# Two-layer transformer trunk: feed-forward stages, softmax attention and gated linear attention

A Trainium2 kernel in raw Bass, and a series of changes to it. Each change is traced through the code, then its result is given.

Each of `L = 2` layers runs a feed-forward stage, a mixing stage with attention, and a second feed-forward stage over `SEQ = 256` tokens held as `T = 2` tiles in `x`. The `sp` queue streams weight units into three slots `w_raw[s]`; the scalar engine copies each unit into `w_hi[s]`, the vector engine puts the remainder into `w_lo[s]`, and the tensor engine sums three products of high and low parts in PSUM. In the mixing stage `sp` and the scalar, vector and tensor engines walk the same list, `PLAN`, each picking out its own entries. Order between engines comes from counted semaphores, where `Signal.at(layer, n)` gives the count to await, and order inside one engine comes from such counts or from `chain.link`, which waits for the linked instruction itself. After the last layer the vector engine writes the normalised result into `xn`, and `sp` sends it to `out`.

## The inputs

The reference program's inputs, by name, type and shape:

~~~text
x: float32 [1, 256, 1024]
c: float32 [1, 1024]
ada_w: float32 [2, 1024, 9216]
ada_b: float32 [2, 9216]
norm1: float32 [2, 1024]
ffn1_w_in: float32 [2, 1024, 5632]
ffn1_w_out: float32 [2, 2816, 1024]
norm_mix: float32 [2, 1024]
mix_w_in: float32 [2, 1024, 6416]
attn_sinks: float32 [2, 16]
gla_w_gate: float32 [2, 16, 512]
gla_b_gate: float32 [2, 512]
gla_out_norm: float32 [2, 256]
mix_w_out: float32 [2, 1024, 1024]
norm2: float32 [2, 1024]
ffn2_w_in: float32 [2, 1024, 5632]
ffn2_w_out: float32 [2, 2816, 1024]
final_norm: float32 [1024]
~~~

## The kernel

This version passes the check below. Parts that the changes do not touch are left out, as marked.

~~~python
from contextlib import ExitStack
import concourse.bass as bass
from concourse import mybir
F32 = mybir.dt.float32
F32R = mybir.dt.float32r
I32 = mybir.dt.int32
ALU = mybir.AluOpType
ACT = mybir.ActivationFunctionType
AX_X = mybir.AxisListType.X
P = 128
L = 2
D = 1024
KD = D // P
SEQ = 256
T = SEQ // P
D_FF = 2816
FC = 256
NJ = D_FF // FC
HEADS, DH, GROUP = 16, 64, 8
GH, DK, DV, RANK = 4, 128, 256, 16
CH = 16
NC = P // CH
EPS = 1e-6
MASKED = -1e30
RSQRT_SEED = float(0x5F3759DF)
UNIT = 2048
KA = 4
QKV0 = RANK + 2 * 128
N_CHUNK = 13
MIX_UNITS = 2 * N_CHUNK + KD // 2
NS = 3
MQ = MIX_UNITS // NS
FFN_UNITS = (NJ, NJ, NJ - 1)
NSEQ = [2 * n + MQ for n in FFN_UNITS]
ADA_W = 3 * D
C_VB0, C_LKV, C_Q, C_VB1, C_KB, C_QB, C_R, C_GB, C_GA = 0, 1, 2, 4, 5, 6, 7, 9, 11
TRANSPOSED = (C_KB, C_QB, C_Q, C_Q + 1)
def mix_width(u):
    return KA * QKV0 if u // 2 == C_LKV else UNIT
HEAD_ORDER = [0, 1, 2, 3, 8, 9, 10, 11, 4, 5, 6, 7, 12, 13, 14, 15]
ADA_AT = ((0, 0), (2, 2), (4, 4), (6, 7), (9, 9), (11, 12), (14, 15), (17, 18))
SPLIT_FIRST = (5, 11, 22)
def mix_plan():
    steps = {
        4: [("gate_z",)], 5: [("gate_log",)], 11: [("gate_exp",), ("ks_diff", 0)], 12: [("k_turn",), ("ks_mul", 0)],
        13: [("q_exp",), ("state",)], 18: [("lin_rms", 0)],
        22: [("lin_norm", 0), ("lin_rms", 1), ("lin_norm", 1)],
    }
    for r in range(4):
        for at, what in ((14, "a"), (15, "o")):
            steps.setdefault(at + 2 * r, []).append((what, r))
        if r:
            steps.setdefault(12 + 2 * r, []).append(("ks_diff", r))
            steps.setdefault(13 + 2 * r, []).append(("ks_mul", r))
    for i in range(HEADS + 2):
        steps.setdefault(6 + i, []).insert(0, ("head", i))
    steps[20].append(("att_norm", 0))
    steps[24] = [("att_norm", 1)]
    split_lo = {u: [("split_lo", u + NS - 1)] for u in range(22)}
    split_lo[22] = [("split_lo", 24), ("split_lo", 25)]
    split_lo.update({23: [("split_lo", 26)], 24: [], 25: [("split_lo", 27), ("split_lo", 28)]})
    plan = []
    for u in range(2 * N_CHUNK):
        plan.append(("unit", u))
        late = u in (11, 13)
        if u == 22:
            plan.append(("split_hi", u + NS))
        if u in SPLIT_FIRST:
            plan += split_lo[u]
        if u % 2 and late:
            plan.append(("evac", u // 2))
        plan += steps.get(u, [])
        if u % 2 and not late:
            plan.append(("evac", u // 2))
        if u not in SPLIT_FIRST and u < 23:
            plan += split_lo[u]
        for k, (two, third) in enumerate(ADA_AT):
            plan += [("ada", k, (0, 1))] * (u == two) + [("ada", k, (2,))] * (u == third)
        if u != 22:
            plan.append(("split_hi", u + NS))
        if u >= 23:
            plan += split_lo[u]
    plan.insert(plan.index(("unit", 2 * N_CHUNK - 1)) + 1, ("merge", 0))
    plan.append(("merge", 1))
    return plan
PLAN = mix_plan()
class Signal:
    def __init__(self, sem, per_layer, before=0, by=1):
        self.sem, self.per_layer, self.before, self.by = sem, per_layer, before, by
    def at(self, layer, n):
        return layer * (self.per_layer * self.by) + (n + self.before) * self.by
class Chain:
# ... lines 93 to 98 left out
    def leave(self):
        assert self.n == self.per_layer, (self.n, self.per_layer)
        self.start, self.n = L * self.per_layer + self.before, 0
    def link(self, ins):
        self.n += 1
        ins.then_inc(self.sem, 1)
        self.engine.wait_ge(self.sem, self.start + self.n)
NEWTON_THREES = (3.0, 12.0, 768.0)
NEWTON_SCALE = 2.0 ** 26
ACT_CHAIN, DVE_CHAIN = 2, 106
def trunk(nc, x_in, cond_in, stream0, stream1, stream2, w_last, ada_first, ada_w, ada_bias, gains, sinks, gate_w, gate_b,
          gla_gain, final_gain, out):
    w_stream = (stream0, stream1, stream2)
    with ExitStack() as ctx:
        def sb(name, shape, dt=F32):
            return ctx.enter_context(nc.sbuf_tensor(name, shape, dt))
        def signal(name, per_layer, before=0, by=1):
            return Signal(ctx.enter_context(nc.semaphore(name)), per_layer, before, by)
# ... lines 117 to 141 left out
        with ExitStack() as ffn_ctx:
            silu_g = ffn_ctx.enter_context(nc.sbuf_tensor("silu_g", [P, T, FC], F32))
            hidden = ffn_ctx.enter_context(nc.sbuf_tensor("hidden", [P, T, FC], F32))
            hid_hi = ffn_ctx.enter_context(nc.sbuf_tensor("hid_hi", [P, 2, SEQ], F32R))
            hid_lo = ffn_ctx.enter_context(nc.sbuf_tensor("hid_lo", [P, 2, SEQ], F32R))
            last_raw = ffn_ctx.enter_context(nc.sbuf_tensor("last_raw", [P, UNIT], F32))
            last_hi = ffn_ctx.enter_context(nc.sbuf_tensor("last_hi", [P, UNIT], F32R))
            last_lo = ffn_ctx.enter_context(nc.sbuf_tensor("last_lo", [P, UNIT], F32R))
        with ExitStack() as first_ctx:
            ada_stage = [first_ctx.enter_context(nc.sbuf_tensor(f"ada_stage{k}", [P, 2 * D], F32)) for k in range(KD)]
            diag = [first_ctx.enter_context(nc.sbuf_tensor(f"diag{t}", [P, P], F32)) for t in range(T)]
# ... lines 153 to 178 left out
        ps = ctx.enter_context(nc.psum_tensor("ps", [P, 8, 512], F32))
        SUMS, HID, Y = 3, 2, 4
        SCORES, TURNED, LIN = 4, 5, 6
        HID_PARTS = NJ + 2
# ... lines 183 to 204 left out
        act_chain = ctx.enter_context(nc.semaphore("act_chain"))
# ... lines 206 to 231 left out
        dve_chain = ctx.enter_context(nc.semaphore("dve_chain"))
# ... lines 233 to 267 left out
        MADE = 9
        CONSTS = 4
        def bank_of(c):
            return 2 * (c % 2)
        def flat(ap):
            return ap.rearrange("p a b -> p (a b)")
        def chunk_done(engine, layer, c):
            u = 2 * c + 1
            engine.wait_ge(used[u % NS].sem, used[u % NS].at(layer, q0[MIX][u % NS] + u // NS + 1))
        def hid_no(f, j, t=1):
            if isinstance(j, int) and j == 0:
# ... lines 279 to 282 left out
        def hid_bank(j, t):
            return ps[:, 1 if (j, t) == (0, 0) else HID, :].rearrange("p (k i) -> p k i", k=2)[:, :, t * P:(t + 1) * P]
        def half_of(buf, t, half):
            return buf[:, half * KA:(half + 1) * KA, t * P:(t + 1) * P]
        def as_tiles(ap):
            return ap.rearrange("p (k i) -> p k i", i=P)
        block = ctx.enter_context(nc.Block())
        @block.sync
        def _(sp):
            sp.dma_start(cond[:, :], cond_in).then_inc(const_in.sem, 16)
            sp.dma_start(gain_cols[:, :, :], gains).then_inc(const_in.sem, 16)
            sp.dma_start(x[:, :, :], x_in).then_inc(const_in.sem, 16)
            sp.wait_ge(first_cleared.sem, 1)
            sp.dma_start(ada_acc[0:1, 1:3, :], ada_bias[0:1, 1:3, :]).then_inc(const_in.sem, 16)
            for k in range(KD):
                sp.dma_start(ada_stage[k][:, :], ada_first[k]).then_inc(stage_in[k].sem, 16)
            def load(s, layer, q, width=UNIT):
                sp.wait_ge(lo_done[s].sem, lo_done[s].at(layer, q))
                sp.dma_start(w_raw[s][:, 0:width],
                             w_stream[s][bass.ds(layer * NSEQ[s] + q, 1)].rearrange("a p n -> p (a n)")[:, 0:width])\
                    .then_inc(raw_in[s].sem, 16)
            def load_ada(layer, n):
                sp.wait_ge(ada_used.sem, ada_used.at(layer, n))
                sp.dma_start(ada_raw[:, :], ada_w[bass.ds(layer * (3 * KD) + n, 1)].rearrange("a p n -> p (a n)"))\
                    .then_inc(ada_in.sem, 16)
            def ffn(layer, stage):
                q = q0[stage]
                for s in range(NS):
                    load(s, layer, q[s])
                load(0, layer, q[0] + 1)
                load(1, layer, q[1] + 1)
                load_ada(layer, stage * KD)
                with sp.Fori(1, KD) as j:
                    load(0, layer, q[0] + 1 + j)
                    load(1, layer, q[1] + 1 + j)
                    load(2, layer, q[2] + j)
                    load_ada(layer, stage * KD + j)
                sp.dma_start(last_raw[:, :], w_last[bass.ds(layer * 2 + ffn_no[stage], 1)]
                             .rearrange("a p n -> p (a n)")).then_inc(last_in.sem, 16)
                with sp.Fori(KD, NJ - 1) as j:
                    load(0, layer, q[0] + 1 + j)
                    load(1, layer, q[1] + 1 + j)
                    load(2, layer, q[2] + j)
            with sp.Fori(0, L) as layer:
                ffn(layer, FFN1)
                for dst, src in ((sink_rows, sinks), (gate_weight, gate_w), (gate_bias, gate_b), (gla_gain_row, gla_gain)):
                    sp.dma_start(dst[:, :], src[bass.ds(layer, 1)].rearrange("a p n -> p (a n)"))\
                        .then_inc(layer_in.sem, 16)
                for u in range(2 * NS - 1):
                    load(u % NS, layer, q0[MIX][u % NS] + u // NS, mix_width(u))
                load_ada(layer, MIX * KD)
                for what, *arg in PLAN:
                    if what == "split_lo" and arg[0] + NS < MIX_UNITS:
                        u = arg[0] + NS
                        load(u % NS, layer, q0[MIX][u % NS] + u // NS)
                    elif what == "ada" and 2 in arg[1] and arg[0] + 1 < KD:
                        load_ada(layer, MIX * KD + arg[0] + 1)
                ffn(layer, FFN2)
            for s in (0, 1):
                load(s, L, 0)
            sp.wait_ge(ada_used.sem, ada_used.at(L, 0))
            sp.dma_start(ada_raw[:, 0:D], final_gain).then_inc(const_in.sem, 16)
            for t in range(T):
                for half in range(2):
                    cols = slice(half * D // 2, (half + 1) * D // 2)
                    sp.wait_ge(final_done.sem, 2 * t + half + 1)
                    sp.dma_start(out[t * P:(t + 1) * P, cols], xn[:, t, cols]).then_inc(out_sent.sem, 16)
            sp.wait_ge(out_sent.sem, 2 * T * 16)
        @block.gpsimd
        def _(pool):
            def seed(n):
                pool.memset(ada_acc[:, :, :], 0.0).then_inc(acc_cleared.sem, 1)
                pool.wait_ge(acc_cleared.sem, n)
                for m in range(3):
                    pool.dma_start(ada_acc[0:1, m, :], ada_bias[n:n + 1, m, :]).then_inc(seeded[m].sem, 16)
            pool.memset(ident[:, :], 0.0).then_inc(made.sem, 1)
            pool.memset(ones[:, :], 1.0).then_inc(made.sem, 1)
            pool.memset(att_mask[:, :], 0.0).then_inc(made.sem, 1)
            pool.memset(gla_mask[:, :], 1.0).then_inc(made.sem, 1)
            pool.wait_ge(made.sem, 4)
            pool.affine_select(out=ident[:, :], in_=ident[:, :], compare_op=ALU.not_equal, fill=1.0, base=0,
                               pattern=[[-1, P]], channel_multiplier=1).then_inc(made.sem, 1)
            pool.affine_select(out=att_mask[:, 0:P], in_=att_mask[:, 0:P], compare_op=ALU.is_gt, fill=MASKED,
                               base=0, pattern=[[1, P]], channel_multiplier=-1).then_inc(made.sem, 1)
            for i in (1, 2):
                pool.affine_select(out=att_mask[:, i * P:(i + 1) * P], in_=att_mask[:, i * P:(i + 1) * P],
                                   compare_op=ALU.is_ge, fill=MASKED, base=0, pattern=[[-1, P]],
                                   channel_multiplier=1).then_inc(made.sem, 1)
            pool.affine_select(out=gla_mask[:, :], in_=gla_mask[:, :], compare_op=ALU.is_ge, fill=0.0, base=0,
                               pattern=[[1, P]], channel_multiplier=-1).then_inc(made.sem, 1)
            pool.wait_ge(stage_used.sem, KD)
            pool.memset(k_scaled[:, :, :, :], 0.0).then_inc(keys_cleared.sem, 1)
            for n in range(3 * L):
                if (n - 1) % 3 == MIX:
                    layer = n // 3
                    for half in range(2):
                        pool.wait_ge(th_used.sem, th_used.at(layer, C_GB + half - C_R + 1))
                        for t in range(T):
                            part = w_gates[:, t, half * 512:(half + 1) * 512].rearrange("p (h v) -> p h v", v=DV)
                            last = pool.tensor_tensor(part, part, gla_gain_row[:, :].rearrange("p (a v) -> p a v", a=1)
                                                      .broadcast_to([P, 512 // DV, DV]), ALU.mult)
                        last.then_inc(gain_done.sem, 1)
                pool.wait_ge(cols_sum.sem, cols_sum.at(0, n))
                seed(n + 1)
        @block.scalar
        def _(act):
            chain = Chain(act, act_chain, ACT_CHAIN)
            def split_hi(s, layer, q, width=UNIT):
                act.wait_ge(raw_in[s].sem, raw_in[s].at(layer, q + 1))
                act.wait_ge(used[s].sem, used[s].at(layer, q))
                act.activation(w_hi[s][:, 0:width], w_raw[s][:, 0:width], ACT.Copy).then_inc(hi_done[s].sem, 1)
            def square(layer, n, t):
                act.wait_ge(x_ready.sem, x_ready.at(layer, (n - 1) * T + t + 1))
                act.activation(xn[:, t, :], x[:, t, :], ACT.Square, accum_out=sum_sq[:, t:t + 1])\
                    .then_inc(squared.sem, 1)
            def prepare(layer, n, t):
                act.wait_ge(x_tr.sem, x_tr.at(layer, (n * T + t) * 2 + 2))
                act.wait_ge(mods_ready.sem, mods_ready.at(layer, n))
                for half, mod in enumerate((h_mod_dve, h_mod_act)):
                    for k in range(KA + 2 * half, KA + 2 * half + 2):
                        last = act.activation(xn[:, t, k * P:(k + 1) * P],
                                              ps[:, 2 * t + 1, (k - KA) * P:(k - KA + 1) * P], ACT.Identity,
                                              bias=mod_shift[:, k:k + 1], scale=mod_scale[:, k:k + 1])
                    if half == 1:
                        last.then_inc(h_mod_act.sem, 1)
                    act.wait_ge(mod.sem, mod.at(layer, n * T + t + 1))
                    act.activation(half_of(h_hi, t, half), as_tiles(xn[:, t, half * 512:(half + 1) * 512]), ACT.Copy)\
                        .then_inc(h_hi_done.sem, 1)
            def gate_half(layer, stage, half):
                act.wait_ge(gate_sum.sem, gate_sum.at(layer, 2 * stage + half + 1))
                act.activation(gate_row[:, half * 512:(half + 1) * 512], ps[:, SUMS, :], ACT.Copy,
                               scale=1.0 if stage == MIX else 0.5).then_inc(gate_row_done.sem, 1)
            def ffn(layer, stage):
                q, f = q0[stage], ffn_no[stage]
                def hid_part(j):
                    act.wait_ge(hid_tr.sem, hid_tr.at(layer, hid_no(f, j)))
                    act.wait_ge(used[2].sem, used[2].at(layer, q[2] + j))
                    act.activation(flat(hid_hi[:, :, :]), ps[:, HID, :], ACT.Copy).then_inc(hid_hi_done.sem, 1)
                def hid_tile(j, t):
                    act.wait_ge(hid_tr.sem, hid_tr.at(layer, hid_no(f, j, t)))
                    if j and t == 0:
                        act.wait_ge(down_t0.sem, down_t0.at(layer, f + 1))
                    elif j:
                        act.wait_ge(used[2].sem, used[2].at(layer, q[2] + NJ - 1))
                    act.activation(hid_hi[:, :, t * P:(t + 1) * P], hid_bank(j, t), ACT.Copy)\
                        .then_inc(hid_hi_done.sem, 1)
                def silu(j, t, first=False):
                    if t == 0:
                        act.wait_ge(gu0_done.sem, gu0_done.at(layer, f * NJ + j + 1))
                    else:
                        act.wait_ge(used[1].sem, used[1].at(layer, q[1] + j + 1))
                    if not first:
                        act.wait_ge(hidden_done.sem, hidden_done.at(layer, (f * NJ + j) * T + t + 1 - T))
                    act.activation(silu_g[:, t, :], ps[:, t, 0:FC], ACT.Silu).then_inc(silu_done.sem, 1)
                split_hi(2, layer, q[2])
                square(layer, stage, 1)
                silu(0, 0, first=True)
                hid_tile(0, 0)
                prepare(layer, stage, 1)
                act.wait_ge(raw_in[0].sem, raw_in[0].at(layer, q[0] + 2))
                act.wait_ge(used[0].sem, used[0].at(layer, q[0] + 1))
                for half, done in enumerate((half_hi_done, hi_done[0])):
                    cols = slice(half * UNIT // 2, (half + 1) * UNIT // 2)
                    act.activation(w_hi[0][:, cols], w_raw[0][:, cols], ACT.Copy).then_inc(done.sem, 1)
                silu(0, 1, first=True)
                split_hi(1, layer, q[1] + 1)
                def step(j):
                    split_hi(0, layer, q[0] + j + 1)
                    for t in range(T):
                        silu(j, t)
                    split_hi(1, layer, q[1] + j + 1)
                    split_hi(2, layer, q[2] + j)
                hid_tile(0, 1)
                step(1)
                with act.Fori(2, NJ - 1) as j:
                    hid_part(j - 1)
                    step(j)
                act.wait_ge(last_in.sem, last_in.at(layer, f + 1))
                act.activation(last_hi[:, :], last_raw[:, :], ACT.Copy).then_inc(last_hi_done.sem, 1)
                gate_half(layer, stage, 0)
                hid_part(NJ - 2)
                split_hi(0, layer, q[0] + NJ)
                for t in range(T):
                    silu(NJ - 1, t)
                split_hi(1, layer, q[1] + NJ)
                hid_tile(NJ - 1, 0)
                gate_half(layer, stage, 1)
                square(layer, stage + 1, 0)
                hid_tile(NJ - 1, 1)
                if stage == FFN1:
                    split_hi(2, layer, q[2] + NJ - 1, mix_width(2))
                prepare(layer, stage + 1, 0)
            def mix(layer):
                square(layer, MIX, 1)
                prepare(layer, MIX, 1)
                for what, *arg in PLAN:
                    if what == "split_hi":
                        u = arg[0]
                        split_hi(u % NS, layer, q0[MIX][u % NS] + u // NS, mix_width(u))
                    elif what == "evac":
                        c, b = arg[0], bank_of(arg[0])
                        if c == C_QB:
                            continue
                        chunk_done(act, layer, c)
                        if c == C_LKV:
                            act.activation(lr_t[0:RANK], ps[0:RANK, b, 0:SEQ], ACT.Copy)
                            act.activation(k_t[:, :], ps[:, b, SEQ:2 * SEQ], ACT.Copy)
                            act.activation(flat(v_att[:, :, :]), ps[:, b + 1, 0:SEQ], ACT.Copy).then_inc(evac_act.sem, 1)
                        elif c == C_KB:
                            act.activation(flat(kb_t[:, :, :]), flat(ps[:, b:b + 2, :]), ACT.Copy)\
# ... lines 493 to 497 left out
                        elif c in (C_VB0, C_VB1):
                            o = 0 if c == C_VB0 else 512
                            act.activation(vb[:, :, o:o + 512], ps[:, b:b + 2, :], ACT.Copy).then_inc(evac_act.sem, 1)
                        else:
                            n = c - C_R
                            if n:
                                act.wait_ge(th_used.sem, th_used.at(layer, n))
                            else:
                                act.wait_ge(q_ready.sem, q_ready.at(layer, 1))
# ... lines 507 to 522 left out
                    elif what == "k_turn":
                        act.wait_ge(k_state_tr.sem, k_state_tr.at(layer, 1))
                        act.activation(k_state_t[:, :], ps[:, LIN, :], ACT.Copy).then_inc(k_state_t_done.sem, 1)
                    elif what == "state":
                        act.wait_ge(state_mm.sem, state_mm.at(layer, 1))
                        act.activation(state[:, :], flat(ps[:, LIN:LIN + 2, :]), ACT.Copy).then_inc(state_done.sem, 1)
                    elif what == "ks_diff":
                        act.wait_ge(ks_diff.sem, ks_diff.at(layer, arg[0] + 1))
# ... lines 531 to 546 left out
                    elif what == "head":
# ... lines 548 to 555 left out
                        if 2 <= i:
                            h = HEAD_ORDER[i - 2]
                            act.wait_ge(turned.sem, turned.at(layer, i))
                            act.activation(xn[:, :, h * DH:(h + 1) * DH],
                                           ps[:, TURNED, 3 * P:4 * P].rearrange("p (t d) -> p t d", t=T),
                                           ACT.Copy).then_inc(att_out.sem, 1)
                        if 1 <= i <= HEADS:
                            act.wait_ge(turned.sem, turned.at(layer, i))
# ... lines 564 to 593 left out
                ffn(layer, FFN2)
            chain.leave()
            square(L, 0, 1)
        @block.vector
        def _(dve):
            chain = Chain(dve, dve_chain, DVE_CHAIN)
            def split_lo(s, layer, q, width=UNIT):
                dve.wait_ge(hi_done[s].sem, hi_done[s].at(layer, q + 1))
                dve.tensor_tensor(w_lo[s][:, 0:width], w_raw[s][:, 0:width], w_hi[s][:, 0:width].bitcast(F32),
                                  ALU.subtract)\
                    .then_inc(lo_done[s].sem, 1)
            def rsqrt(y, v, tmp, sums, width):
                chain.link(dve.tensor_scalar(v, sums, 1.0 / width, EPS, ALU.mult, ALU.add))
                chain.link(dve.tensor_scalar(y.bitcast(I32), v.bitcast(I32), -0.5, RSQRT_SEED, ALU.mult, ALU.add))
                for n in range(3):
                    chain.link(dve.scalar_tensor_tensor(out=tmp, in0=y, scalar=-0.5, in1=y, op0=ALU.mult, op1=ALU.mult))
                    chain.link(dve.tensor_tensor(tmp, tmp, v, ALU.mult))
                    last = dve.scalar_tensor_tensor(out=y, in0=tmp, scalar=1.5, in1=y, op0=ALU.add, op1=ALU.mult)
                    if n < 2:
                        chain.link(last)
                return last
            def norm(layer, n, t):
                v, y = newton[:, 0, t:t + 1], rstd[:, t:t + 1]
                r = newton[:, 1, t:t + 1]
                dve.wait_ge(squared.sem, squared.at(layer, n * T + t + 1))
                chain.link(dve.tensor_scalar(v, sum_sq[:, t:t + 1], NEWTON_SCALE / D, NEWTON_SCALE * EPS,
                                             ALU.mult, ALU.add))
                chain.link(dve.tensor_scalar(y.bitcast(I32), v.bitcast(I32), -0.5, RSQRT_SEED - 2.0 ** 31,
                                             ALU.mult, ALU.add))
                for three in NEWTON_THREES:
                    chain.link(dve.scalar_tensor_tensor(out=r, in0=y, scalar=y, in1=v, op0=ALU.mult, op1=ALU.mult))
                    chain.link(dve.scalar_tensor_tensor(out=y, in0=r, scalar=three, in1=y, op0=ALU.subtract,
                                                        op1=ALU.mult))
            def norm_diag(layer, n, t):
                norm(layer, n, t)
                dve.tensor_scalar(diag[t][:, :], ident[:, :], rstd[:, t:t + 1], None, ALU.mult)\
                    .then_inc(diag_done.sem, 1)
            def modulate(layer, n, t):
                dve.wait_ge(mods_ready.sem, mods_ready.at(layer, n))
                dve.wait_ge(x_tr.sem, x_tr.at(layer, (n * T + t) * 2 + 1))
                for k in range(KA):
                    last = dve.tensor_scalar(xn[:, t, k * P:(k + 1) * P], ps[:, 2 * t, k * P:(k + 1) * P],
                                             mod_scale[:, k:k + 1], mod_shift[:, k:k + 1], ALU.mult, ALU.add)
                last.then_inc(h_mod_dve.sem, 1)
            def second_part(layer, n, t, half):
                dve.wait_ge(h_hi_done.sem, h_hi_done.at(layer, (n * T + t) * 2 + half + 1))
                dve.tensor_tensor(half_of(h_lo, t, half), as_tiles(xn[:, t, half * 512:(half + 1) * 512]),
                                  half_of(h_hi, t, half).bitcast(F32), ALU.subtract).then_inc(h_ready.sem, 1)
            def prepare(layer, n, t):
                modulate(layer, n, t)
                for half in range(2):
                    second_part(layer, n, t, half)
            def gate_y(layer, stage, t):
                if t == 0:
                    dve.wait_ge(gate_row_done.sem, gate_row_done.at(layer, 2 * stage + 2))
                    dve.wait_ge(y0_done.sem, y0_done.at(layer, stage + 1))
                elif stage == MIX:
                    dve.wait_ge(used[2].sem, used[2].at(layer, q0[MIX][2] + MQ))
                else:
                    dve.wait_ge(last_used.sem, last_used.at(layer, ffn_no[stage] + 1))
                chain.link(dve.tensor_tensor(xn[:, t, :], flat(ps[:, Y + 2 * t:Y + 2 * t + 2, :]), gate_row[:, :],
                                             ALU.mult))
            def add_to_x(t):
                dve.tensor_tensor(x[:, t, :], x[:, t, :], xn[:, t, :], ALU.add).then_inc(x_ready.sem, 1)
            def next_stage(layer, stage):
                take_mods(layer, stage, layer * 3 + (stage + 1))
                modulate(layer, stage + 1, 0)
                second_part(layer, stage + 1, 0, 0)
                gate_y(layer, stage, 1)
                second_part(layer, stage + 1, 0, 1)
                add_to_x(1)
            def add_ada(layer, stage, k, vectors=(0, 1, 2)):
                n = stage * KD + k
                dve.wait_ge(ada_in.sem, ada_in.at(layer, n + 1))
                dve.wait_ge(ada_used.sem, ada_used.at(layer, n))
                col = cond[:, k:k + 1] if isinstance(k, int) else cond[:, bass.ds(k, 1)]
                for m in vectors:
                    last = dve.scalar_tensor_tensor(out=ada_acc[:, m, :], in0=ada_raw[:, m * D:(m + 1) * D], scalar=col,
                                                    in1=ada_acc[:, m, :], op0=ALU.mult, op1=ALU.add)
                if 2 in vectors:
                    last.then_inc(ada_used.sem, 1)
            def take_mods(layer, stage, n_gain):
                dve.wait_ge(cols_sum.sem, cols_sum.at(layer, stage + 1))
                dve.tensor_copy(mod_shift[:, :], ps[:, SUMS, 0:KD])
                gain = gain_cols[:, n_gain:n_gain + 1, :] if isinstance(n_gain, int) else gain_cols[:, bass.ds(n_gain, 1), :]
                dve.scalar_tensor_tensor(out=mod_scale[:, :], in0=ps[:, SUMS, KD:2 * KD], scalar=1.0,
                                         in1=flat(gain), op0=ALU.add, op1=ALU.mult).then_inc(mods_ready.sem, 1)
            def ffn(layer, stage):
                q, f = q0[stage], ffn_no[stage]
                def hid_part(j):
                    dve.wait_ge(hid_hi_done.sem, hid_hi_done.at(layer, hid_no(f, j)))
                    dve.tensor_tensor(flat(hid_lo[:, :, :]), ps[:, HID, :], flat(hid_hi[:, :, :]).bitcast(F32),
                                      ALU.subtract).then_inc(hid_ready.sem, 1)
                def hid_tile(j, t):
                    dve.wait_ge(hid_hi_done.sem, hid_hi_done.at(layer, hid_no(f, j, t)))
                    rows = (slice(None), slice(None), slice(t * P, (t + 1) * P))
                    dve.tensor_tensor(hid_lo[rows], hid_bank(j, t), hid_hi[rows].bitcast(F32), ALU.subtract)\
                        .then_inc(hid_ready.sem, 1)
                def gated(j, t):
                    dve.wait_ge(silu_done.sem, silu_done.at(layer, (f * NJ + j) * T + t + 1))
                    dve.tensor_tensor(hidden[:, t, :], silu_g[:, t, :], ps[:, t, FC:2 * FC], ALU.mult)\
                        .then_inc(hidden_done.sem, 1)
# ... lines 696 to 708 left out
                for half in range(2):
                    if half == 0:
                        dve.wait_ge(half_hi_done.sem, half_hi_done.at(layer, f + 1))
                    else:
                        dve.wait_ge(hi_done[0].sem, hi_done[0].at(layer, q[0] + 2))
                    cols = slice(half * UNIT // 2, (half + 1) * UNIT // 2)
                    last = dve.tensor_tensor(w_lo[0][:, cols], w_raw[0][:, cols], w_hi[0][:, cols].bitcast(F32),
# ... lines 716 to 733 left out
                hid_part(NJ - 2)
                split_lo(0, layer, q[0] + NJ)
                for t in range(T):
                    gated(NJ - 1, t)
                hid_tile(NJ - 1, 0)
                split_lo(1, layer, q[1] + NJ)
                gate_y(layer, stage, 0)
                add_to_x(0)
                norm_diag(layer, stage + 1, 0)
                hid_tile(NJ - 1, 1)
                next_stage(layer, stage)
            def mix(layer):
                norm_diag(layer, MIX, 1)
                prepare(layer, MIX, 1)
                for m in range(3):
                    dve.wait_ge(seeded[m].sem, seeded[m].at(layer, MIX + 1))
                dve.wait_ge(layer_in.sem, layer_in.at(layer, 4))
                chain.link(dve.tensor_scalar(gla_gain_row[:, :], gla_gain_row[:, :], 0.25, None, ALU.mult))
                for what, *arg in PLAN:
                    if what == "split_lo":
                        u = arg[0]
                        split_lo(u % NS, layer, q0[MIX][u % NS] + u // NS, mix_width(u))
                    elif what == "ada":
                        add_ada(layer, MIX, *arg)
                    elif what == "evac":
                        c, b = arg[0], bank_of(arg[0])
                        if c == C_QB:
                            chunk_done(dve, layer, c)
# ... lines 762 to 768 left out
                        if c < C_GB:
                            dve.scalar_tensor_tensor(out=w_gates[cols], in0=th_buf, scalar=1.0, in1=ps[:, b:b + 2, :],
                                                     op0=ALU.add, op1=ALU.mult).then_inc(th_used.sem, 1)
                        elif c < C_GA:
                            dve.scalar_tensor_tensor(out=w_gates[cols], in0=th_buf, scalar=1.0, in1=w_gates[cols],
                                                     op0=ALU.add, op1=ALU.mult).then_inc(th_used.sem, 1)
                        else:
                            dve.scalar_tensor_tensor(out=xn[cols], in0=th_buf, scalar=1.0, in1=xn[cols],
                                                     op0=ALU.add, op1=ALU.mult).then_inc(th_used.sem, 1)
                            dve.wait_ge(th_used.sem, th_used.at(layer, n + 1))
                            dve.tensor_tensor(xn[cols], xn[cols], vb[cols], ALU.add).then_inc(merged.sem, 1)
                    elif what == "gate_z":
                        dve.wait_ge(z_mm.sem, z_mm.at(layer, 1))
# ... lines 782 to 785 left out
                    elif what == "gate_log":
# ... lines 787 to 795 left out
                        dve.tensor_tensor(k_state[:, :, :], g_cum[:, :, P - 1:P].broadcast_to([P, GH, P]),
                                          g_cum[:, :, 0:P], ALU.subtract).then_inc(diffs_done.sem, 1)
                        by_chunk = flat(g_cum[:, :, :]).rearrange("p (c i) -> p c i", i=CH)
                        dve.tensor_tensor(flat(z_buf[:, :, :]).rearrange("p (c i) -> p c i", i=CH), by_chunk,
                                          by_chunk[:, :, 0:1].broadcast_to([P, GH * SEQ // CH, CH]),
                                          ALU.subtract).then_inc(diffs_done.sem, 1)
                    elif what == "gate_exp":
                        dve.wait_ge(exps_done.sem, exps_done.at(layer, 1))
# ... lines 804 to 846 left out
                        t = arg[0]
                        heads = slice(t * GH, (t + 1) * GH)
                        dve.wait_ge(lin_squared.sem, lin_squared.at(layer, 2 * t + 2))
                        chain.link(rsqrt(gla_rstd[:, heads], gla_nt[:, 0, heads], gla_nt[:, 1, heads], gla_ss[:, heads], DV))
                    elif what == "lin_norm":
                        t = arg[0]
                        dve.wait_ge(gain_done.sem, gain_done.at(layer, 2))
                        for h in range(GH):
                            o, w = (b[:, t, h * DV:(h + 1) * DV] for b in (vb, w_gates))
                            last = dve.scalar_tensor_tensor(out=o, in0=o, scalar=gla_rstd[:, t * GH + h:t * GH + h + 1],
                                                            in1=w, op0=ALU.mult, op1=ALU.mult)
                        chain.link(last)
                    elif what == "head" and arg[0] < HEADS:
# ... lines 860 to 872 left out
                    elif what == "att_norm":
# ... lines 874 to 877 left out
                        dve.wait_ge(soft_ready.sem, soft_ready.at(layer, done))
                        dve.tensor_tensor(part, neg_max[:, heads, :], sinks_twice, ALU.add).then_inc(sink_diff.sem, 1)
                        dve.wait_ge(sink_exp_done.sem, sink_exp_done.at(layer, arg[0] + 1))
                        chain.link(dve.tensor_tensor(part, row_sum[:, heads, :], part, ALU.add))
# ... lines 882 to 891 left out
                        for t in range(T):
                            last = dve.tensor_tensor(half_of(h_lo, t, half), as_tiles(ps[:, 2 - 2 * half + t, :]),
                                                     half_of(h_hi, t, half).bitcast(F32), ALU.subtract)
                        last.then_inc(mrg_ready.sem, 1)
                split_lo(2, layer, q0[MIX][2] + MQ - 1)
                split_lo(0, layer, q0[FFN2][0])
                gate_y(layer, MIX, 0)
                add_to_x(0)
                norm_diag(layer, FFN2, 0)
                split_lo(1, layer, q0[FFN2][1])
                next_stage(layer, MIX)
            dve.memset(ada_acc[:, 1:3, :], 0.0).then_inc(first_cleared.sem, 1)
            for s in range(NS):
                dve.nop().then_inc(lo_done[s].sem, 1)
# ... lines 906 to 926 left out
                chain.enter(layer)
                ffn(layer, FFN1)
                mix(layer)
                ffn(layer, FFN2)
            chain.leave()
            dve.wait_ge(const_in.sem, (CONSTS + 1) * 16)
            dve.wait_ge(h_ready.sem, h_ready.at(L, 2))
            for t in range(T):
                if t:
                    norm(L, 0, t)
                for half in range(2):
                    cols = slice(half * D // 2, (half + 1) * D // 2)
                    dve.scalar_tensor_tensor(out=xn[:, t, cols], in0=x[:, t, cols], scalar=rstd[:, t:t + 1],
                                             in1=ada_raw[:, cols], op0=ALU.mult, op1=ALU.mult).then_inc(final_done.sem, 1)
        @block.tensor
        def _(pe):
            def product(o, lhs, rhs, start, stop, shared=False):
                for n, (a, b) in enumerate(((0, 0), (1, 0), (0, 1))):
                    last = pe.matmul(o, lhs[a], rhs[b], start=start and n == 0, stop=stop and n == 2,
                                     skip_group_check=shared)
                return last
            def unit_ready(s, layer, q):
                pe.wait_ge(lo_done[s].sem, lo_done[s].at(layer, q + 1))
            def prepare(layer, n, t):
                pe.wait_ge(diag_done.sem, diag_done.at(layer, n * T + t + 1))
                for half in range(2):
                    for k in range(KA):
                        o = (half * KA + k) * P
                        last = pe.matmul(ps[:, 2 * t + half, k * P:(k + 1) * P], x[:, t, o:o + P], diag[t][:, :],
                                         start=True, stop=True)
                    last.then_inc(x_tr.sem, 1)
            def h_is_ready(layer, n, t, half):
                pe.wait_ge(h_ready.sem, h_ready.at(layer, (n * T + t) * 2 + half + 1))
            def h_tile(k, t):
                return [part[:, k, t * P:(t + 1) * P] for part in (h_hi, h_lo)]
            def w_cols(s, a, b):
                return [part[s][:, a:b] for part in (w_hi, w_lo)]
# ... lines 964 to 986 left out
            def ffn(layer, stage):
# ... lines 988 to 1014 left out
                def hid_is_ready(j, t=1):
                    pe.wait_ge(hid_ready.sem, hid_ready.at(layer, hid_no(f, j, t)))
# ... lines 1017 to 1037 left out
                hid_is_ready(0, 1)
                down(1, (hid_hi, hid_lo), (w_hi[2], w_lo[2]), 0, True, False).then_inc(used[2].sem, 1)
                with pe.Fori(2, NJ - 1) as j:
                    up0(j)
# ... lines 1042 to 1050 left out
                unit_ready(2, layer, q[2] + NJ - 2)
                down(0, (hid_hi, hid_lo), (w_hi[2], w_lo[2]), 0, False, False).then_inc(down_t0.sem, 1)
                sum_gate(layer, stage, 1)
                pe.wait_ge(last_lo_done.sem, last_lo_done.at(layer, f + 1))
                hid_is_ready(NJ - 1, 0)
                down(0, (hid_hi, hid_lo), (last_hi, last_lo), 0, False, True).then_inc(y0_done.sem, 1)
                pe.wait_ge(gate_row_done.sem, gate_row_done.at(layer, 2 * stage + 2))
                down(1, (hid_hi, hid_lo), (w_hi[2], w_lo[2]), 0, False, False, sums=True).then_inc(used[2].sem, 1)
                turn(NJ - 1, 1).then_inc(hid_tr.sem, 1)
                prepare(layer, stage + 1, 0)
                hid_is_ready(NJ - 1, 1)
                down(1, (hid_hi, hid_lo), (last_hi, last_lo), 0, False, True).then_inc(last_used.sem, 1)
            def evacuated(layer, c):
# ... lines 1064 to 1067 left out
                elif c < C_GB:
                    pe.wait_ge(th_used.sem, th_used.at(layer, c - C_R + 1))
                else:
                    pe.wait_ge(tanh_done.sem, tanh_done.at(layer, c - C_R + 1))
            def turn_merged(layer, half):
                pe.wait_ge(merged.sem, merged.at(layer, half + 1))
# ... lines 1074 to 1141 left out
            def mix(layer):
# ... lines 1143 to 1148 left out
                for what, *arg in PLAN:
                    if what == "unit" and arg[0] >= 2:
                        unit(layer, arg[0])
                    elif what == "gate_z":
                        pe.wait_ge(evac_act.sem, evac_act.at(layer, C_LKV + 1))
                        pe.wait_ge(layer_in.sem, layer_in.at(layer, 4))
                        for h in range(GH):
# ... lines 1156 to 1237 left out
def kernel(**inputs):
# ... lines 1239 to 1242 left out
    def tiles(w):
        return w.reshape(w.shape[0] // P, P, w.shape[1]).transpose(1, 0, 2)
# ... lines 1245 to 1293 left out
    def cols(v):
        return v.reshape(-1, P).T
# ... lines 1296 to 1315 left out
    args = [nc.dram_tensor(k, v.shape, mybir.dt.from_np(v.dtype), kind="ExternalInput").ap() for k, v in arrays.items()]
    out = nc.dram_tensor("out", (SEQ, D), F32, kind="ExternalOutput").ap()
# ... lines 1318 to 1321 left out
~~~

## The check

Each version is built for the chip and then run in the instruction-level simulator with its race detector on. The run must end, and the outputs must be finite and agree with the reference within bounds. A version can fail by a data race (a PSUM bank conflict among them), a semaphore race, a deadlock, NaN or inf, wrong values, a read of memory that it has not written, or a refusal by the build. The simulator fills memory that was never written with NaN and refuses most reads of bytes that still belong to an earlier tile.

## Change 1, to the kernel above

~~~diff
--- before.py
+++ after.py
@@ -930,7 +930,6 @@
                 ffn(layer, FFN2)
             chain.leave()
             dve.wait_ge(const_in.sem, (CONSTS + 1) * 16)
-            dve.wait_ge(h_ready.sem, h_ready.at(L, 2))
             for t in range(T):
                 if t:
                     norm(L, 0, t)
~~~

The change deletes the vector engine's wait on `h_ready` for the count `h_ready.at(L, 2)`, which stood before the final products are written into `xn`. Two things are to be checked: whether the final write of `xn[:, 0, 512:1024]` is still ordered behind the read of those columns in `second_part`, and whether the scalar engine has finished its accesses to `xn[:, 0, :]` by then.

`second_part(layer, stage + 1, 0, 1)` reads `xn[:, 0, 512:1024]` on the vector engine and raises `h_ready`. In `next_stage` it stands after `gate_y(layer, stage, 1)`, whose `chain.link` waits for nothing later than the product in `gate_y`; `add_to_x(1)` follows with no wait. `chain.leave()` is an assert and a Python reset. The `const_in` wait counts DMAs, the last of them behind `ada_used`, which `add_ada` raises. So the `half == 0` product has its last reader covered by the link, but the `half == 1` product writes `xn[:, 0, 512:1024]` with no wait counting that subtraction.

The scalar engine's `prepare` raises `h_hi_done` once per half after its accesses to `xn[:, 0, :]`, and `second_part` awaited both counts. `square(L, 0, 1)` touches tile 1 only, so this side is ordered.

The Trainium skill's PSUM page calls the vector queue strict FIFO, and `add_to_x(1)` and the first product stand in between, so harm on a chip is unlikely. The check demands a semaphore, and this write races with that read.

Verdict: it fails with a data race.

Result: the version failed with a data race.

~~~text
RaceCondition: Single-core race (core 0)
WRITE(xn) without proper synchronization with prior op READ(xn) which is DVE instruction #1143, but this WRITE is only synchronized with DVE instructions through #1142.
Prior Instruction I-3260 : DVE TensorTensor wait:S[h_hi_done]>=R[DVE_tmp_3257] out=[dt.float32r@h_lo_set+1024:[[2048, 128], [256, 4], [1, 128]]] in=[dt.float32@xn_set+512:[[2048, 128], [1, 512]], dt.float32@h_hi_set+1024:[[2048, 128], [256, 4], [1, 128]]] op=AluOpType.subtract  update:S[h_ready]++1
[cut]
~~~

## Change 2, to the kernel above

~~~diff
--- before.py
+++ after.py
@@ -628,22 +628,18 @@
                 norm(layer, n, t)
                 dve.tensor_scalar(diag[t][:, :], ident[:, :], rstd[:, t:t + 1], None, ALU.mult)\
                     .then_inc(diag_done.sem, 1)
-            def modulate(layer, n, t):
+            def prepare(layer, n, t):
                 dve.wait_ge(mods_ready.sem, mods_ready.at(layer, n))
                 dve.wait_ge(x_tr.sem, x_tr.at(layer, (n * T + t) * 2 + 1))
                 for k in range(KA):
                     last = dve.tensor_scalar(xn[:, t, k * P:(k + 1) * P], ps[:, 2 * t, k * P:(k + 1) * P],
                                              mod_scale[:, k:k + 1], mod_shift[:, k:k + 1], ALU.mult, ALU.add)
                 last.then_inc(h_mod_dve.sem, 1)
-            def second_part(layer, n, t, half):
-                dve.wait_ge(h_hi_done.sem, h_hi_done.at(layer, (n * T + t) * 2 + half + 1))
-                dve.tensor_tensor(half_of(h_lo, t, half), as_tiles(xn[:, t, half * 512:(half + 1) * 512]),
-                                  half_of(h_hi, t, half).bitcast(F32), ALU.subtract).then_inc(h_ready.sem, 1)
-            def prepare(layer, n, t):
-                modulate(layer, n, t)
                 for half in range(2):
-                    second_part(layer, n, t, half)
-            def gate_y(layer, stage, t):
+                    dve.wait_ge(h_hi_done.sem, h_hi_done.at(layer, (n * T + t) * 2 + half + 1))
+                    dve.tensor_tensor(half_of(h_lo, t, half), as_tiles(xn[:, t, half * 512:(half + 1) * 512]),
+                                      half_of(h_hi, t, half).bitcast(F32), ALU.subtract).then_inc(h_ready.sem, 1)
+            def residual(layer, stage, t):
                 if t == 0:
                     dve.wait_ge(gate_row_done.sem, gate_row_done.at(layer, 2 * stage + 2))
                     dve.wait_ge(y0_done.sem, y0_done.at(layer, stage + 1))
@@ -653,15 +649,11 @@
                     dve.wait_ge(last_used.sem, last_used.at(layer, ffn_no[stage] + 1))
                 chain.link(dve.tensor_tensor(xn[:, t, :], flat(ps[:, Y + 2 * t:Y + 2 * t + 2, :]), gate_row[:, :],
                                              ALU.mult))
-            def add_to_x(t):
                 dve.tensor_tensor(x[:, t, :], x[:, t, :], xn[:, t, :], ALU.add).then_inc(x_ready.sem, 1)
             def next_stage(layer, stage):
                 take_mods(layer, stage, layer * 3 + (stage + 1))
-                modulate(layer, stage + 1, 0)
-                second_part(layer, stage + 1, 0, 0)
-                gate_y(layer, stage, 1)
-                second_part(layer, stage + 1, 0, 1)
-                add_to_x(1)
+                prepare(layer, stage + 1, 0)
+                residual(layer, stage, 1)
             def add_ada(layer, stage, k, vectors=(0, 1, 2)):
                 n = stage * KD + k
                 dve.wait_ge(ada_in.sem, ada_in.at(layer, n + 1))
@@ -737,8 +729,7 @@
                     gated(NJ - 1, t)
                 hid_tile(NJ - 1, 0)
                 split_lo(1, layer, q[1] + NJ)
-                gate_y(layer, stage, 0)
-                add_to_x(0)
+                residual(layer, stage, 0)
                 norm_diag(layer, stage + 1, 0)
                 hid_tile(NJ - 1, 1)
                 next_stage(layer, stage)
@@ -895,8 +886,7 @@
                         last.then_inc(mrg_ready.sem, 1)
                 split_lo(2, layer, q0[MIX][2] + MQ - 1)
                 split_lo(0, layer, q0[FFN2][0])
-                gate_y(layer, MIX, 0)
-                add_to_x(0)
+                residual(layer, MIX, 0)
                 norm_diag(layer, FFN2, 0)
                 split_lo(1, layer, q0[FFN2][1])
                 next_stage(layer, MIX)
@@ -930,7 +920,6 @@
                 ffn(layer, FFN2)
             chain.leave()
             dve.wait_ge(const_in.sem, (CONSTS + 1) * 16)
-            dve.wait_ge(h_ready.sem, h_ready.at(L, 2))
             for t in range(T):
                 if t:
                     norm(L, 0, t)
~~~

The change folds `modulate`, `second_part`, `gate_y` and `add_to_x` into `prepare` and `residual`, runs `prepare` whole before `residual` for tile 1, and deletes the final `h_ready` wait. Two things are to be checked: whether the final writes of `xn[:, 0, :]` are ordered behind the last reads in `prepare`, and whether both `h_hi_done` counts awaited in `prepare` can arrive before `residual` for tile 1 runs.

The two subtractions in `prepare(layer, stage + 1, 0)` are the vector engine's last reads of `xn[:, 0, 0:512]` and `xn[:, 0, 512:1024]`. `next_stage` now calls `residual(layer, stage, 1)` after both. Its product passes through `chain.link`, which raises `dve_chain` at completion and makes the engine wait for that count. The Trainium skill's PSUM page states that the vector queue is strict FIFO, so this wait covers both reads, and the final products are issued after it. `residual` holds one link, as `gate_y` did, so `DVE_CHAIN` stays 106.

The scalar `prepare` awaits `x_tr` at its second count, `mods_ready` and `h_mod_dve` before it raises `h_hi_done` for half 0. In the kernel above the vector engine already awaited that count ahead of `gate_y(layer, stage, 1)`, so none of these needs tile 1's residual. Half 1 adds one wait, `h_mod_act`, raised by the scalar engine's own activation just before. Both counts therefore arrive, and `residual` for tile 1 is reached.

Verdict: it passes the check.

Result: the version passed the check.

## Change 3, on top of change 2

~~~diff
--- before.py
+++ after.py
@@ -39,7 +39,7 @@
     return KA * QKV0 if u // 2 == C_LKV else UNIT
 HEAD_ORDER = [0, 1, 2, 3, 8, 9, 10, 11, 4, 5, 6, 7, 12, 13, 14, 15]
 ADA_AT = ((0, 0), (2, 2), (4, 4), (6, 7), (9, 9), (11, 12), (14, 15), (17, 18))
-SPLIT_FIRST = (5, 11, 22)
+SPLIT_FIRST = (5, 11, 21, 22)
 def mix_plan():
     steps = {
         4: [("gate_z",)], 5: [("gate_log",)], 11: [("gate_exp",), ("ks_diff", 0)], 12: [("k_turn",), ("ks_mul", 0)],
@@ -343,11 +343,9 @@
             sp.wait_ge(ada_used.sem, ada_used.at(L, 0))
             sp.dma_start(ada_raw[:, 0:D], final_gain).then_inc(const_in.sem, 16)
             for t in range(T):
-                for half in range(2):
-                    cols = slice(half * D // 2, (half + 1) * D // 2)
-                    sp.wait_ge(final_done.sem, 2 * t + half + 1)
-                    sp.dma_start(out[t * P:(t + 1) * P, cols], xn[:, t, cols]).then_inc(out_sent.sem, 16)
-            sp.wait_ge(out_sent.sem, 2 * T * 16)
+                sp.wait_ge(final_done.sem, t + 1)
+                sp.dma_start(out[t * P:(t + 1) * P, :], xn[:, t, :]).then_inc(out_sent.sem, 16)
+            sp.wait_ge(out_sent.sem, T * 16)
         @block.gpsimd
         def _(pool):
             def seed(n):
@@ -923,10 +921,8 @@
             for t in range(T):
                 if t:
                     norm(L, 0, t)
-                for half in range(2):
-                    cols = slice(half * D // 2, (half + 1) * D // 2)
-                    dve.scalar_tensor_tensor(out=xn[:, t, cols], in0=x[:, t, cols], scalar=rstd[:, t:t + 1],
-                                             in1=ada_raw[:, cols], op0=ALU.mult, op1=ALU.mult).then_inc(final_done.sem, 1)
+                dve.scalar_tensor_tensor(out=xn[:, t, :], in0=x[:, t, :], scalar=rstd[:, t:t + 1], in1=ada_raw[:, 0:D],
+                                         op0=ALU.mult, op1=ALU.mult).then_inc(final_done.sem, 1)
         @block.tensor
         def _(pe):
             def product(o, lhs, rhs, start, stop, shared=False):
~~~

The change adds 21 to `SPLIT_FIRST` and makes the final product and its output DMA one instruction per tile instead of two halves. Two things are to be checked: whether `split_lo` of unit 23 waits on nothing that the vector engine's later steps of unit 21 must release, and whether each `final_done` count that `sp` awaits covers all of `xn[:, t, :]`.

`split_lo` of unit 23 awaits `hi_done[2]` alone. `split_hi` of unit 23 raises it, and `plan.append(("split_hi", u + NS))` places that entry at the end of unit 20's part. It awaits `raw_in[2]`, whose load `sp` issues at the `split_lo` 20 entry in unit 18's part, and `used[2]` counted through unit 20. The entries now behind `split_lo` 23 are `("head", 15)`, `("o", 3)` and `("evac", 10)`; none of them raises these semaphores for unit 23, and in the list that the scalar engine walks `split_hi` 23 stands ahead of them too. The `used[2]` wait also puts the write of `w_lo[2]` behind unit 20's matmuls. `ADA_AT` ends at 18, so the loads that `sp` issues keep their order.

The final product writes `xn[:, t, :]`, all 1,024 columns, in one instruction and raises `final_done` once at its completion. `sp` awaits 1 for tile 0 and 2 for tile 1, so each count covers a whole tile. Two DMAs add 2 × 16 = 32 to `out_sent`, which equals `T * 16`.

Verdict: it passes the check.

Result: the version passed the check.

## Change 4, on top of change 2

~~~diff
--- before.py
+++ after.py
@@ -343,11 +343,9 @@
             sp.wait_ge(ada_used.sem, ada_used.at(L, 0))
             sp.dma_start(ada_raw[:, 0:D], final_gain).then_inc(const_in.sem, 16)
             for t in range(T):
-                for half in range(2):
-                    cols = slice(half * D // 2, (half + 1) * D // 2)
-                    sp.wait_ge(final_done.sem, 2 * t + half + 1)
-                    sp.dma_start(out[t * P:(t + 1) * P, cols], xn[:, t, cols]).then_inc(out_sent.sem, 16)
-            sp.wait_ge(out_sent.sem, 2 * T * 16)
+                sp.wait_ge(final_done.sem, t + 1)
+                sp.dma_start(out[t * P:(t + 1) * P, :], xn[:, t, :]).then_inc(out_sent.sem, 16)
+            sp.wait_ge(out_sent.sem, T * 16)
         @block.gpsimd
         def _(pool):
             def seed(n):
~~~

The change makes `sp` send each tile of `xn` in one DMA after waiting for `final_done` to reach `t + 1`, and sets the last `out_sent` wait to `T * 16`. Two things are to be checked: whether `final_done` at `t + 1` means that both halves of `xn[:, t, :]` are written, and whether `T * 16` equals the total that the output DMAs add to `out_sent`.

The vector engine still loops `for half in range(2)` in its final products, and each product writes 512 columns of `xn[:, t, :]` and raises `final_done` by one. The counts are 1 after `xn[:, 0, 0:512]`, 2 after `xn[:, 0, 512:1024]`, and 3 and 4 after the halves of tile 1. For `t = 0`, `sp` awaits `t + 1`, which is 1, and its DMA then reads all 1,024 columns of `xn[:, 0, :]`. Columns 512 to 1023 come from the second product, and no wait on `sp` ahead of that DMA counts that product.

The DMA for `t = 1` carries the same fault: it awaits 2, which is reached before either half of tile 1 is written. `sp` issues the `t = 0` DMA first, so its fault is met first.

Two DMAs of 16 increments each add 32 to `out_sent`, and `T * 16` is 32, so the closing wait is consistent. The DMA runs beside the vector engine, so on a chip too it can send the old contents of `xn[:, 0, 512:1024]` to `out`.

Verdict: it fails with a data race.

Result: the version failed with a data race.

~~~text
RaceCondition: Single-core race (core 0)
READ(xn) without proper synchronization with prior op WRITE(xn) which is DVE instruction #1146, but this READ is only synchronized with DVE instructions through #1145. The current op is SDMA packets on HWDGE queue of SP (qSPDynamicHW) engines 0,1,2,3,4,5,6,7,8,9,10,11,12,13,14,15 (#263 on engine 0).
Prior Instruction I-3262 : DVE TensorScalarPtr out=[dt.float32@xn_set+512:[[2048, 128], [1, 512]]] in=[dt.float32@x_set+512:[[2048, 128], [1, 512]], dt.float32@rstd_set:[[2, 128], [1, 1]], dt.float32@ada_raw_set+512:[[3072, 128], [1, 512]]] op0=AluOpType.mult reverse0=False op1=AluOpType.mult reverse1=False apply_transpose=False is_tensor_scalar_addr=False is_scalar_tensor_tensor=True is_tensor_tensor_scan=False negate_second_output=False  update:S[final_done]++1
[cut]
~~~
